# A change to a kernel

A Trainium2 kernel in Tile. Each change is traced through the code before it is run; then its result is given, and at the end why.

## The inputs

From the reference program:

~~~python
D_MODEL = 1024
BATCH = 1
SEQ = 1024
DEPTH = 1
SSD_EXPAND = 2
SSD_INNER = SSD_EXPAND * D_MODEL
SSD_HEAD_DIM = 64
SSD_HEADS = SSD_INNER // SSD_HEAD_DIM
SSD_GROUPS = 4
SSD_HEADS_PER_GROUP = SSD_HEADS // SSD_GROUPS
SSD_STATE = 128
SSD_CONV = 4
SSD_CHUNK = 128
SSD_CONV_DIM = SSD_INNER + 2 * SSD_GROUPS * SSD_STATE
POOL_WINDOWS = (2, 4, 8, 16)
POOL_GROUPS = len(POOL_WINDOWS)
POOL_WIDTH = D_MODEL
POOL_GROUP_DIM = POOL_WIDTH // POOL_GROUPS
FFN_HIDDEN = 2816
FFN_CONV = 3
N_BRANCHES = 2
N_MOD = 6
EPS = 1e-6
IN_WIDTH = SSD_INNER + SSD_CONV_DIM + SSD_HEADS + POOL_WIDTH + N_BRANCHES * D_MODEL
kernel_name = "hybrid_ssd_pool_convglu_adaln_block"
_first_inputs = setup_inputs
_narrow_inputs = setup_inputs
~~~

The reference program's inputs, by name, type and shape:

~~~text
x: float32 [1, 1024, 1024]
c: float32 [1, 1024]
w_ada: float32 [1, 1024, 6144]
b_ada: float32 [1, 6144]
g_norm1: float32 [1, 1024]
w_in: float32 [1, 1024, 8224]
ssd_conv_w: float32 [1, 4, 3072]
ssd_conv_b: float32 [1, 3072]
ssd_dt_bias: float32 [1, 32]
ssd_a_log: float32 [1, 32]
ssd_d: float32 [1, 32]
g_ssd_norm: float32 [1, 2048]
w_ssd_out: float32 [1, 2048, 1024]
w_pool_grp: float32 [1, 4, 256, 256]
pool_scale: float32 [1, 1024]
w_pool_out: float32 [1, 1024, 1024]
w_out: float32 [1, 1024, 1024]
g_norm2: float32 [1, 1024]
w_ffn_in: float32 [1, 1024, 5632]
ffn_conv_w: float32 [1, 3, 2816]
ffn_conv_b: float32 [1, 2816]
w_ffn_out: float32 [1, 2816, 1024]
g_final: float32 [1024]
~~~

## The kernel

This version passes the check below.

~~~python
from contextlib import ExitStack
import numpy as np
import concourse.bass as bass
import concourse.tile as tile
from concourse import mybir
from concourse._compat import with_exitstack
F32 = mybir.dt.float32
F32R = mybir.dt.float32r
AF = mybir.ActivationFunctionType
ALU = mybir.AluOpType
AX = mybir.AxisListType
PSUM = bass.MemoryType.PSUM
P = 128
S = 1024
T = 512
NC = 8
G = 4
EPS = 1e-6
FH = 2816
NH = FH // P
Z0, X0, B0, C0, DT0, PI0, GT0 = 0, 2048, 4096, 4608, 5120, 5152, 6176
DT_AFTER = 13
POUT_AT = (3, 7, 11, 15, 19, 23, 27, 30)
def in_pairs():
    out = []
    for g in range(4):
        out.append((("B", g), ("C", g)))
    for i in range(8):
        out.append((("xs", 2 * i), ("xs", 2 * i + 1)))
    for i in range(8):
        out.append((("z", 2 * i), ("z", 2 * i + 1)))
        if i % 2 == 0:
            out.append((("p", i), ("p", i + 1)))
    for i in range(8):
        out.append((("g", 2 * i), ("g", 2 * i + 1)))
    return out
def in_column(t):
    kind, i = t
    return {"z": Z0, "xs": X0, "B": B0, "C": C0, "p": PI0, "g": GT0}[kind] + i * P
PCOL = {}
_at = 0
for _n, _w in (("b_ada", 48), ("g1", 8), ("cw", 96), ("cb", 24), ("d", 16), ("gs", 16), ("ps", 8),
               ("g2", 8), ("fw", 66), ("fb", 22), ("gf", 8), ("dtb", 1)):
    PCOL[_n] = _at
    _at += _w
NPRM = _at
MOD = {"shift1": 0, "scale1": 8, "gate1": 16, "shift2": 24, "scale2": 32, "gate2": 40}
@with_exitstack
def block_kernel(ctx, tc, xT, crow, wada, prm_d, alog, w_in, w_dt, w_grp, w_pout, w_sout, w_out, w_fin, w_fout,
                 cst, outT):
    nc = tc.nc
    V, A, PL, PE = nc.vector, nc.scalar, nc.gpsimd, nc.tensor
    def dram(name, shape):
        return tc.dram_tile(shape, F32, name=name)
    xbc_d = dram("xbc_d", [24, P, S])
    z_d = dram("z_d", [16, P, S])
    pool_d = dram("pool_d", [8, P, S])
    gate_d = dram("gate_d", [16, P, S])
    dt_d = dram("dt_d", [32, S])
    row_d = dram("row_d", [NC, 32, P])
    dtp_d = dram("dtp_d", [P, 4, 256])
    y_d = dram("y_d", [16, P, S])
    mix_d = dram("mix_d", [8, P, S])
    m_d = dram("m_d", [8, P, S])
    h1_d = dram("h1_d", [8, P, S])
    hid_d = dram("hid_d", [NH, P, S])
    ffn_d = dram("ffn_d", [8, P, S])
    const = ctx.enter_context(tc.tile_pool(name="const", bufs=1))
    ident = const.tile([P, P], F32, name="ident")
    tri = const.tile([P, P], F32, name="tri")
    ones = const.tile([P, P], F32, name="ones")
    rcnt = const.tile([P, 16], F32, name="rcnt")
    prm = const.tile([P, NPRM], F32, name="prm")
    mod = const.tile([P, 48], F32, name="mod")
    gs1 = const.tile([P, 8], F32, name="gs1")
    gs2 = const.tile([P, 8], F32, name="gs2")
    eps = const.tile([P, 1], F32, name="eps")
    cond_stack = ExitStack()
    cond = cond_stack.enter_context(tc.tile_pool(name="condp", bufs=1, side="right")).tile([P, 1024], F32, name="cond")
    V.memset(eps, EPS)
    def pcol(name, i=0):
        c = PCOL[name] + i
        return prm[:, c:c + 1]
    def mcol(name, i):
        c = MOD[name] + i
        return mod[:, c:c + 1]
    wp = ctx.enter_context(tc.tile_pool(name="wp", bufs=1))
    def split(dst, src, lo_eng=None):
        A.copy(dst[:, 0], src)
        (lo_eng or V).tensor_tensor(dst[:, 1], src, dst[:, 0].bitcast(F32), op=ALU.subtract)
    def load_w(wd, half):
        raws = []
        for b in range(2):
            r = wp.tile([P, 2, half * P], F32, name="wr", tag="wr", bufs=3, padded_shape=[P, 2, T])
            nc.sync.dma_start(r, wd[:, 2 * b:2 * b + 2])
            raws.append(r)
        return {"21": raws[0][:, 0], "11": raws[0][:, 1], "12": raws[1][:, 0], "22": raws[1][:, 1]}
    def wform(src, n):
        t = wp.tile([P, 2, n], F32R, name="wf", tag="wf", bufs=9, padded_shape=[P, 2, T])
        split(t, src)
        return t
    def wsum(a, b, op, n):
        t = wp.tile([P, n], F32, name="wsum", tag="ws", bufs=4, padded_shape=[P, T])
        PL.tensor_tensor(t, a, b, op=op)
        return t
    class Forms:
        def __init__(self, n, tmp, alloc1, alloc2):
            self.n, self.tmp, self.alloc = n, tmp, (alloc1, alloc2)
            self.f = {}
            self.order = tuple(range(n))
        def put(self, which, name, j, src, eng=None):
            t = self.alloc[which](name, j)
            split(t, src, eng)
            self.f[name, j] = t
        def first(self, j, x1, b22, eng=None):
            eng = eng or V
            b11, b12 = x1[:, :T], x1[:, T:]
            t1, t2 = self.tmp(), self.tmp()
            eng.tensor_tensor(t1, b12, b11, op=ALU.subtract)
            self.put(0, "11", j, b11)
            eng.tensor_tensor(t2, b22, t1, op=ALU.subtract)
            self.put(0, "T2", j, t2)
            self.put(0, "T1", j, t1)
        def second(self, j, x1, x2):
            b11, b12, b21, b22 = x1[:, :T], x1[:, T:], x2[:, :T], x2[:, T:]
            t3 = self.tmp()
            PL.tensor_tensor(t3, b22, b12, op=ALU.subtract)
            self.put(1, "T3", j, t3)
            self.put(1, "21", j, b21)
            self.put(1, "22", j, b22)
            PL.tensor_tensor(b11, b21, b11, op=ALU.subtract)
            PL.tensor_tensor(b11, b11, t3, op=ALU.subtract)
            self.put(1, "T4", j, b11)
    def form_alloc(pool):
        return lambda name, j: pool.tile([P, 2, T], F32R, name=f"x{name}_{j}", tag=f"x{name}_{j}")
    def wino_pair(ps, tmp, cfp, wd, forms, kouter=False, hook=None, cbufs=4):
        half = forms.n
        n = half * P
        raw = load_w(wd, half)
        s1 = wsum(raw["21"], raw["22"], ALU.add, n)
        s2 = wsum(s1, raw["11"], ALU.subtract, n)
        s3 = wsum(raw["11"], raw["21"], ALU.subtract, n)
        s4 = wsum(raw["12"], s2, ALU.subtract, n)
        bx, bz, bw = (ps.tile([P, T], F32, name=m, tag="g", bufs=6) for m in ("bx", "bz", "bw"))
        def go(bank, a, x, start):
            w = wform(a, n)
            for i, k in enumerate(forms.order):
                one(bank, w, x, k, start and i == 0, i == half - 1)
        def one(bank, w, x, k, start, stop):
            for i, (wi, xi) in enumerate(((0, 0), (0, 1), (1, 0))):
                PE.matmul(bank, w[:, wi, k * P:(k + 1) * P], forms.f[x, k][:, xi], start=start and i == 0,
                          stop=stop and i == 2, skip_group_check=True)
        c1 = cfp.tile([P, S], F32, name="cf", tag="cf", bufs=cbufs)
        c2 = cfp.tile([P, S], F32, name="cf", tag="cf", bufs=cbufs)
        hook = hook or (lambda fi, h, c: None)
        p1, u2, cc = tmp(), tmp(), tmp()
        if kouter:
            ws = [(bx, wform(raw["11"], n), "11"), (bz, wform(s2, n), "T2"), (bw, wform(s1, n), "T1")]
            for i, k in enumerate(forms.order):
                for bank, w, x in ws:
                    one(bank, w, x, k, i == 0, i == half - 1)
            A.copy(p1, bx)
        else:
            go(bx, raw["11"], "11", True)
            A.copy(p1, bx)
            go(bz, s2, "T2", True)
        V.tensor_tensor(u2, bz, p1, op=ALU.add)
        if not kouter:
            go(bw, s1, "T1", True)
        V.tensor_tensor(cc, bw, p1, op=ALU.add)
        go(bz, s3, "T3", False)
        V.tensor_tensor(c2[:, T:], bz, cc, op=ALU.add)
        hook(1, 1, c2)
        go(bx, raw["12"], "21", False)
        A.copy(c1[:, :T], bx)
        hook(0, 0, c1)
        go(bw, s4, "22", False)
        V.tensor_tensor(c1[:, T:], bw, u2, op=ALU.add)
        hook(0, 1, c1)
        go(bz, raw["22"], "T4", False)
        V.tensor_tensor(c2[:, :T], bz, p1, op=ALU.add)
        hook(1, 0, c2)
        return c1, c2
    def expln_set():
        ins = A.preload_act_table_set("natural_log_exp_and_others")
        tc.keep_in_program_order(ins)
        return ins
    def pool(name, **kw):
        return tc.tile_pool(name=name, bufs=1, reuse_waits="tile", **kw)
    def hsl(h):
        return slice(h * T, (h + 1) * T)
    psm = ctx.enter_context(pool("psm", space=PSUM))
    psa_stack = ExitStack()
    psa = psa_stack.enter_context(pool("psa", space=PSUM))
    xpool_stack = ExitStack()
    xpool = xpool_stack.enter_context(pool("xpool", side="right"))
    KO = (0, 4, 1, 5, 2, 6, 3, 7)
    nc.sync.dma_start(cond, crow.partition_broadcast(P))
    nc.sync.dma_start(ones, cst[:, 2 * P:3 * P])
    xt = [None] * 8
    for k in KO:
        t = xpool.tile([P, S], F32, name=f"x{k}")
        nc.sync.dma_start(t, xT[k])
        xt[k] = t
    A.activation(cond, cond, AF.Silu)
    nc.sync.dma_start(prm, prm_d)
    def ada(pool_, f, **kw):
        wt = pool_.tile([P, 1024], F32, name="wa", **kw)
        nc.sync.dma_start(wt, wada[f])
        V.tensor_tensor_reduce(out=wt, in0=wt, in1=cond, scale=1.0, scalar=0.0, op0=ALU.mult, op1=ALU.add,
                               accum_out=mod[:, f:f + 1])
    with pool("adap") as adap:
        rstd1 = adap.tile([P, S], F32, name="rstd1")
        ss = [psm.tile([P, T], F32, name="ss", tag="m", bufs=2) for _ in range(2)]
        for i, k in enumerate(KO):
            sq = adap.tile([P, S], F32, name="sq", tag="sq", bufs=2)
            A.activation(sq, xt[k], AF.Square)
            for h in range(2):
                PE.matmul(ss[h], ones, sq[:, hsl(h)], start=i == 0, stop=i == 7)
        with tc.issue_after(expln_set().ins):
            for h in range(2):
                A.activation(rstd1[:, hsl(h)], ss[h], AF.Ln, bias=eps, scale=1.0 / 1024)
            A.activation(rstd1, rstd1, AF.Exp, scale=-0.5)
        wdt = adap.tile([P, 8, 32], F32, name="wdt", tag="wdt")
        nc.sync.dma_start(wdt, w_dt)
        dps = [psm.tile([P, T], F32, name="ss", tag="m", bufs=2) for _ in range(2)]
        for i, k in enumerate(KO):
            for f in (8 + k, k):
                ada(adap, f, tag="wa", bufs=6)
            V.tensor_tensor(mod[:, k:k + 1], mod[:, k:k + 1], pcol("b_ada", k), op=ALU.add)
            V.tensor_scalar(mod[:, 8 + k:9 + k], mod[:, 8 + k:9 + k], pcol("b_ada", 8 + k), 1.0, op0=ALU.add,
                            op1=ALU.add)
            V.tensor_tensor(gs1[:, k:k + 1], mod[:, 8 + k:9 + k], pcol("g1", k), op=ALU.mult)
            (V if i < 3 else PL).tensor_tensor(xt[k], xt[k], rstd1, op=ALU.mult)
            A.activation(xt[k], xt[k], AF.Identity, bias=mcol("shift1", k), scale=gs1[:, k:k + 1])
            for h in range(2):
                PE.matmul(dps[h][:32], wdt[:, k], xt[k][:, hsl(h)], start=i == 0, stop=i == 7)
        dtr = adap.tile([32, S], F32, name="dtr", tag="dtr")
        for h in range(2):
            A.activation(dtr[:, hsl(h)], dps[h][:32], AF.Identity, bias=pcol("dtb")[:32])
        nc.sync.dma_start(dt_d, dtr)
    nc.sync.dma_start(ident, cst[:, 0:P])
    nc.sync.dma_start(tri, cst[:, P:2 * P])
    nc.sync.dma_start(rcnt, cst[:, 3 * P:3 * P + 16])
    xf_stack = ExitStack()
    xf1 = xf_stack.enter_context(pool("xf1"))
    xf2 = xf_stack.enter_context(pool("xf2"))
    def xtmp():
        return wp.tile([P, T], F32, name="xtmp", tag="ws", bufs=4)
    forms = Forms(4, xtmp, form_alloc(xf1), form_alloc(xf2))
    for j in range(4):
        forms.first(j, xt[j], xt[j + 4][:, T:])
    for j in range(4):
        forms.second(j, xt[j], xt[j + 4])
    xpool_stack.close()
    cfp_stack = ExitStack()
    cfp = cfp_stack.enter_context(pool("cfp", side="right"))
    evp = cfp_stack.enter_context(pool("evp", side="right"))
    def acct():
        return cfp.tile([P, S], F32, name="acc", tag="acc", bufs=2)
    def evt():
        return evp.tile([P, T], F32, name="ev", tag="ev", bufs=4)
    def conv(dst, src, wname, bname, i, taps):
        A.activation(dst, src, AF.Identity, bias=pcol(bname, i), scale=pcol(wname, i * taps + taps - 1))
        for k in range(1, taps):
            V.scalar_tensor_tensor(out=dst[:, k:], in0=src[:, :S - k], scalar=pcol(wname, i * taps + taps - 1 - k),
                                   in1=dst[:, k:], op0=ALU.mult, op1=ALU.add)
    def in_epilogue(t, c):
        kind, i = t
        if kind in ("B", "C", "xs"):
            ct = i if kind == "xs" else (16 if kind == "B" else 20) + i
            sl = i if kind == "xs" else 16 + 2 * i + (kind == "C")
            o = acct()
            conv(o, c, "cw", "cb", ct, 4)
            A.activation(o, o, AF.Silu)
            nc.sync.dma_start(xbc_d[sl], o)
        elif kind == "z":
            A.activation(c, c, AF.Silu)
            nc.sync.dma_start(z_d[i], c)
        elif kind == "g":
            A.activation(c, c, AF.Sigmoid)
            nc.sync.dma_start(gate_d[i], c)
        else:
            w = 2 << (i // 2)
            cur, d = c, 1
            while d < w:
                o = acct()
                (PL if i % 2 else V).tensor_tensor(o[:, d:], cur[:, d:], cur[:, :S - d], op=ALU.add)
                V.tensor_copy(o[:, :d], cur[:, :d])
                cur, d = o, d * 2
            e = evp.tile([P, 16], F32, name="edge", tag="edge", bufs=1)
            V.tensor_tensor(e[:, :w - 1], cur[:, :w - 1], rcnt[:, :w - 1], op=ALU.mult)
            V.tensor_tensor(e[:, :w - 1], e[:, :w - 1], c[:, :w - 1], op=ALU.subtract)
            V.scalar_tensor_tensor(out=cur[:, w - 1:], in0=cur[:, w - 1:], scalar=1.0 / w, in1=c[:, w - 1:],
                                   op0=ALU.mult, op1=ALU.subtract)
            V.tensor_copy(cur[:, :w - 1], e[:, :w - 1])
            nc.sync.dma_start(pool_d[i], cur)
    def dt_chain():
        dtn = cfp.tile([P, S], F32, name="dtn", tag="acc", bufs=2)
        nc.sync.dma_start(dtn[:32], dt_d)
        w = cfp.tile([P, 4, 256], F32, name="dtw", tag="cf", bufs=4)
        o = cfp.tile([P, 4, 256], F32, name="dto", tag="cf", bufs=4)
        x, te, t2, dt = (w[:, i] for i in range(4))
        a2, ld, dd, ee = (o[:, i] for i in range(4))
        tp = psm.tile([P, NC, 32], F32, name="tp", tag="m", bufs=2)
        for c in range(NC):
            PE.transpose(tp[:, c], dtn[:32, c * P:(c + 1) * P], ident[:32, :32])
        V.tensor_copy(x, tp.rearrange("p c h -> p (c h)"))
        V.scalar_tensor_tensor(out=te, in0=x, scalar=-1.0, in1=x, op0=ALU.mult, op1=ALU.min)
        A.activation(te, te, AF.Exp)
        V.tensor_scalar(t2, te, 2.0, None, op0=ALU.add)
        V.reciprocal(t2, t2)
        V.tensor_tensor(te, te, t2, op=ALU.mult)
        V.tensor_tensor(t2, te, te, op=ALU.mult)
        V.tensor_scalar(dt, t2, 1.0 / 17, 1.0 / 15, op0=ALU.mult, op1=ALU.add)
        for k in (13, 11, 9, 7, 5, 3):
            V.tensor_tensor(dt, dt, t2, op=ALU.mult)
            V.tensor_scalar(dt, dt, 1.0 / k, None, op0=ALU.add)
        V.tensor_tensor(dt, dt, t2, op=ALU.mult)
        V.scalar_tensor_tensor(out=dt, in0=dt, scalar=1.0, in1=te, op0=ALU.add, op1=ALU.mult)
        V.tensor_scalar(x, x, 0.0, None, op0=ALU.max)
        V.scalar_tensor_tensor(out=dt, in0=dt, scalar=2.0, in1=x, op0=ALU.mult, op1=ALU.add)
        an = t2[:, :32]
        nc.sync.dma_start(an, alog.partition_broadcast(P))
        A.activation(an, an, AF.Exp)
        da = te
        V.scalar_tensor_tensor(out=da.rearrange("p (c h) -> p c h", h=32), in0=dt.rearrange("p (c h) -> p c h", h=32),
                               scalar=-1.0, in1=an[:, None, :].broadcast_to([P, NC, 32]), op0=ALU.mult, op1=ALU.mult)
        acum = x
        pa = psm.tile([P, 256], F32, name="pa", tag="m", bufs=2)
        PE.matmul(pa, tri, da, start=True, stop=True)
        V.tensor_copy(acum, pa)
        pt = psm.tile([P, 256], F32, name="pt", tag="m", bufs=2)
        PE.matmul(pt, ones, da, start=True, stop=True)
        V.tensor_tensor(dd, pt, acum, op=ALU.subtract)
        V.tensor_scalar(dd, dd, 0.0, None, op0=ALU.min)
        A.activation(dd, dd, AF.Exp)
        A.activation(ee, pt, AF.Exp)
        V.tensor_tensor(dd, dd, dt, op=ALU.mult)
        V.tensor_scalar(dt, dt, 1e-38, None, op0=ALU.max)
        A.activation(ld, dt, AF.Ln)
        V.tensor_tensor(a2, acum, ld, op=ALU.subtract)
        nc.sync.dma_start(dtp_d, o)
        rowt = cfp.tile([P, NC, P], F32, name="rowt", tag="acc", bufs=2)
        for h in range(2):
            pr = psm.tile([32, 4, P], F32, name="pr", tag="m", bufs=2)
            for c in range(4):
                cc = 4 * h + c
                PE.transpose(pr[:, c], acum[:, cc * 32:(cc + 1) * 32], ident)
            V.tensor_copy(rowt[:32, 4 * h:4 * h + 4], pr)
        nc.sync.dma_start(row_d.rearrange("c h l -> h c l"), rowt[:32])
    ada_left = list(range(16, 48))
    for n, (ta, tb) in enumerate(in_pairs()):
        c1, c2 = wino_pair(psa, evt, cfp, w_in[n], forms, kouter=n == 0)
        in_epilogue(ta, c1)
        in_epilogue(tb, c2)
        if n == DT_AFTER:
            dt_chain()
        if n >= 1:
            ada(wp, ada_left.pop(0), tag="wr", bufs=3)
        if n == 30:
            ada(wp, ada_left.pop(0), tag="wr", bufs=3)
    V.tensor_tensor(mod[:, 16:], mod[:, 16:], prm[:, PCOL["b_ada"] + 16:PCOL["b_ada"] + 48], op=ALU.add)
    V.scalar_tensor_tensor(out=gs2, in0=mod[:, 32:40], scalar=1.0, in1=prm[:, PCOL["g2"]:PCOL["g2"] + 8],
                           op0=ALU.add, op1=ALU.mult)
    cfp_stack.close()
    cond_stack.close()
    xf_stack.close()
    psa_stack.close()
    pb_stack = ExitStack()
    xp = pb_stack.enter_context(pool("xp"))
    ssd_stack = ExitStack()
    sp = ssd_stack.enter_context(pool("sp", side="right"))
    pss = ssd_stack.enter_context(pool("pss", space=PSUM))
    lnexp = expln_set()
    def expln(*a, **k):
        with tc.issue_after(lnexp.ins):
            A.activation(*a, **k)
    dtp = sp.tile([P, 4, 256], F32, name="dtp")
    nc.sync.dma_start(dtp, dtp_d)
    state = [sp.tile([P, T], F32, name=f"state{g}") for g in range(G)]
    def front(c, g):
        cs = slice(c * P, (c + 1) * P)
        hs = slice(c * 32 + g * 8, c * 32 + g * 8 + 8)
        xs = sp.tile([P, 4, P], F32, name="xs", bufs=3)
        nc.sync.dma_start(xs, xbc_d[4 * g:4 * g + 4, :, cs].rearrange("j p l -> p j l"))
        bc = sp.tile([P, 2, P], F32, name="bc", bufs=3)
        nc.sync.dma_start(bc, xbc_d[16 + 2 * g:18 + 2 * g, :, cs].rearrange("j p l -> p j l"))
        row = sp.tile([P, 8, P], F32, name="row", bufs=2)
        nc.sync.dma_start(row, row_d[c, 8 * g:8 * g + 8].partition_broadcast(P))
        zs = sp.tile([P, 4, P], F32, name="zs", bufs=3)
        nc.sync.dma_start(zs, z_d[4 * g:4 * g + 4, :, cs].rearrange("j p l -> p j l"))
        bt, ct = bc[:, 0], bc[:, 1]
        cb = pss.tile([P, 3, P], F32, name="cb", tag="cb", bufs=2)
        PE.matmul(cb[:, 0], bt, ct, start=True, stop=True)
        xtp = pss.tile([P, 8, 64], F32, name="xtp", tag="tr")
        xv = xtp.rearrange("p h d -> p (h d)")
        for j in range(4):
            PE.transpose(xv[:, j * P:(j + 1) * P], xs[:, j], ident)
        xk = sp.tile([P, 8, 64], F32, name="xk", bufs=2)
        A.copy(xk, xtp)
        cbm = sp.tile([P, P], F32, name="cbm", bufs=2)
        V.tensor_tensor(cbm, cb[:, 0], tri, op=ALU.mult)
        e = sp.tile([P, 8, P], F32, name="e", bufs=2)
        for h in range(8):
            q = c * 32 + g * 8 + h
            V.tensor_scalar(e[:, h], row[:, h], dtp[:, 0, q:q + 1], dtp[:, 1, q:q + 1], op0=ALU.subtract, op1=ALU.min)
        expln(e, e, AF.Exp)
        V.tensor_tensor(e, e, cbm[:, None, :].broadcast_to([P, 8, P]), op=ALU.mult)
        yd = pss.tile([P, 4, P], F32, name="yd", tag="yd")
        for h in range(8):
            o = 64 * (h % 2)
            PE.matmul(yd[o:o + 64, h // 2], xk[:, h], e[:, h], start=True, stop=True, skip_group_check=True)
        er = yo = None
        if c:
            er = sp.tile([P, 4, P], F32, name="er", bufs=2)
            rv = row.rearrange("p (j i) l -> p i j l", i=2)
            for i in range(2):
                expln(er[64 * i:64 * i + 64], rv[64 * i:64 * i + 64, i], AF.Exp)
            yo = pss.tile([P, 4, P], F32, name="yo", tag="yo")
            for j in range(4):
                PE.matmul(yo[:, j], state[g][:, j * P:(j + 1) * P], ct, start=True, stop=True, skip_group_check=True)
        if c < NC - 1:
            PE.transpose(cb[:, 1], bt, ident)
            bk = sp.tile([P, P], F32, name="bk", bufs=2)
            A.copy(bk, cb[:, 1])
            xde = sp.tile([P, 8, 64], F32, name="xde", bufs=2)
            PL.tensor_tensor(xde, xk, dtp[:, 2, hs][:, :, None].broadcast_to([P, 8, 64]), op=ALU.mult)
            sn = pss.tile([P, T], F32, name="sn", tag="sn")
            PE.matmul(sn, bk, xde.rearrange("p h d -> p (h d)"), start=True, stop=True)
            if c:
                sv = state[g].rearrange("p (h d) -> p h d", d=64)
                PL.tensor_tensor(sv, sv, dtp[:, 3, hs][:, :, None].broadcast_to([P, 8, 64]), op=ALU.mult)
                V.tensor_tensor(state[g], sn, state[g], op=ALU.add)
            else:
                A.copy(state[g], sn)
        return cs, g, xs, zs, cb, yd, yo, er
    def back(cs, g, xs, zs, cb, yd, yo, er):
        yv = sp.tile([P, 4, P], F32, name="yv", bufs=3)
        for j in range(4):
            V.scalar_tensor_tensor(out=yv[:, j], in0=xs[:, j], scalar=pcol("d", 4 * g + j), in1=yd[:, j],
                                   op0=ALU.mult, op1=ALU.add)
        if yo is not None:
            V.tensor_tensor(er, yo, er, op=ALU.mult)
            PL.tensor_tensor(yv, yv, er, op=ALU.add)
        PL.tensor_tensor(yv, yv, zs, op=ALU.mult)
        sq = sp.tile([P, 4, P], F32, name="sq", bufs=1)
        A.activation(sq, yv, AF.Square)
        for j in range(4):
            PE.matmul(cb[:, 2], ones, sq[:, j], start=j == 0, stop=j == 3, skip_group_check=True)
        rs = sp.tile([P, P], F32, name="rs", bufs=2)
        expln(rs, cb[:, 2], AF.Ln, bias=eps, scale=1.0 / 512)
        expln(rs, rs, AF.Exp, scale=-0.5)
        V.tensor_tensor(yv, yv, rs[:, None, :].broadcast_to([P, 4, P]), op=ALU.mult)
        nc.sync.dma_start(y_d[4 * g:4 * g + 4, :, cs].rearrange("j p l -> p j l"), yv)
    def half_tile():
        return wp.tile([P, T], F32, name="ht", tag="ws", bufs=4)
    def pool_gemms():
        pb = []
        for g in range(4):
            px = {}
            for k in range(2):
                raw = wp.tile([P, S], F32, name="wr", tag="wr", bufs=3)
                nc.sync.dma_start(raw, pool_d[2 * g + k])
                for h in range(2):
                    px[k, h] = wform(raw[:, hsl(h)], T)
            wr = wp.tile([P, T], F32, name="wr", tag="wr", bufs=3, padded_shape=[P, 2 * T])
            nc.sync.dma_start(wr, w_grp[g])
            wv = wform(wr, T).rearrange("p s (k f) -> p s k f", k=2)
            for f in range(2):
                o = xp.tile([P, 2, 2, T], F32R, name=f"pb{2 * g + f}", tag=f"pb{2 * g + f}")
                for h in range(2):
                    q = psm.tile([P, T], F32, name="q", tag="m", bufs=2)
                    n = 0
                    for k in range(2):
                        for wi, xi in ((0, 0), (0, 1), (1, 0)):
                            PE.matmul(q, wv[:, wi, k, f * P:(f + 1) * P], px[k, h][:, xi], start=n == 0, stop=n == 5)
                            n += 1
                    pf = half_tile()
                    A.mul(pf, q, pcol("ps", 2 * g + f))
                    split(o[:, h], pf)
                pb.append(o)
                yield
        for j in range(4):
            raw = load_w(w_pout[j], 4)
            wq = {k: wform(raw[k], T) for k in ("11", "12", "21", "22")}
            for f, lo, hi in ((j, "11", "12"), (j + 4, "21", "22")):
                for h in range(2):
                    gb = half_tile()
                    nc.sync.dma_start(gb, gate_d[8 + f, :, hsl(h)])
                    q = psm.tile([P, T], F32, name="q", tag="m", bufs=2)
                    n = 0
                    for k in range(8):
                        wt = wq[lo if k < 4 else hi]
                        ks = slice((k % 4) * P, (k % 4 + 1) * P)
                        for wi, xi in ((0, 0), (0, 1), (1, 0)):
                            PE.matmul(q, wt[:, wi, ks], pb[k][:, h, xi], start=n == 0, stop=n == 23)
                            n += 1
                    V.tensor_tensor(gb, q, gb, op=ALU.mult)
                    nc.sync.dma_start(mix_d[f, :, hsl(h)], gb)
                    yield
    work = pool_gemms()
    for _ in range(4):
        next(work)
    todo = [(c, g) for c in range(NC) for g in range(G)]
    pend = front(*todo[0])
    for _ in range(4):
        next(work)
    for n in range(32):
        nxt = front(*todo[n + 1]) if n < 31 else None
        back(*pend)
        pend = nxt
        if n in POUT_AT:
            next(work, None)
    ssd_stack.close()
    ps2 = ctx.enter_context(pool("ps2", space=PSUM))
    ev2 = ctx.enter_context(pool("ev2", side="right"))
    cf2 = ctx.enter_context(pool("cf2", side="right"))
    xg1 = ctx.enter_context(pool("xg1", side="right"))
    for _ in work:
        pass
    pb_stack.close()
    xg2 = ctx.enter_context(pool("xg2"))
    total = ev2.tile([P, S], F32, name="total")
    def cf():
        return cf2.tile([P, S], F32, name="cf", tag="cf", bufs=5)
    def hacc():
        return cf2.tile([P, T], F32, name="hacc", tag="hacc", bufs=2)
    def etmp():
        return ev2.tile([P, T], F32, name="etmp", tag="ev", bufs=4)
    def load_forms(src, pairs, fix=None, have=None):
        fm = Forms(len(pairs), etmp, form_alloc(xg1), form_alloc(xg2))
        have = have or {}
        for j, (ka, kb) in enumerate(pairs):
            if ka in have:
                fm.first(j, have[ka], have[kb][:, T:])
                continue
            x1 = cf()
            nc.sync.dma_start(x1, src[ka])
            b22 = etmp()
            nc.sync.dma_start(b22, src[kb, :, T:])
            if fix:
                fix(x1, ka)
                fix(b22, kb)
            fm.first(j, x1, b22)
        for j, (ka, kb) in enumerate(pairs):
            if ka in have:
                fm.second(j, have[ka], have[kb])
                continue
            x1, x2 = cf(), cf()
            nc.sync.dma_start(x1, src[ka])
            nc.sync.dma_start(x2, src[kb])
            if fix:
                fix(x1, ka)
                fix(x2, kb)
            fm.second(j, x1, x2)
        return fm
    def ygain(t, k):
        A.mul(t, t, pcol("gs", k))
    have = {}
    for pn in range(2):
        forms = load_forms(y_d, [(8 * pn + j, 8 * pn + 4 + j) for j in range(4)], fix=ygain)
        for j in range(4):
            def merge(fi, h, c):
                f = j + 4 * fi
                ga, mx = hacc(), hacc()
                nc.sync.dma_start(ga, gate_d[f, :, hsl(h)])
                nc.sync.dma_start(mx, (mix_d if pn == 0 else m_d)[f, :, hsl(h)])
                V.tensor_tensor(c[:, hsl(h)], c[:, hsl(h)], ga, op=ALU.mult)
                V.tensor_tensor(c[:, hsl(h)], c[:, hsl(h)], mx, op=ALU.add)
                if pn == 0 or j < 3:
                    nc.sync.dma_start(m_d[f, :, hsl(h)], c[:, hsl(h)])
            cs = wino_pair(ps2, etmp, cf2, w_sout[j, pn], forms, hook=merge, cbufs=5)
    have = {3: cs[0], 7: cs[1]}
    def sumsq(h, c, first):
        if first:
            A.activation(total[:, hsl(h)], c, AF.Square)
        else:
            q = hacc()
            A.activation(q, c, AF.Square)
            PL.tensor_tensor(total[:, hsl(h)], total[:, hsl(h)], q, op=ALU.add)
    def to_rstd(last):
        for h in (1, 0):
            q = psm.tile([P, T], F32, name="ss", tag="m", bufs=2)
            PE.matmul(q, ones, total[:, hsl(h)], start=True, stop=False)
            for i, t in enumerate(last[h]):
                s = hacc()
                A.activation(s, t, AF.Square)
                PE.matmul(q, ones, s, start=False, stop=i == len(last[h]) - 1)
            A.activation(total[:, hsl(h)], q, AF.Ln, bias=eps, scale=1.0 / 1024)
            A.activation(total[:, hsl(h)], total[:, hsl(h)], AF.Exp, scale=-0.5)
    forms = load_forms(m_d, [(j, j + 4) for j in range(4)], have=have)
    for j in range(4):
        def residual(fi, h, c):
            f = j + 4 * fi
            xr = hacc()
            nc.sync.dma_start(xr, xT[f, :, hsl(h)])
            V.scalar_tensor_tensor(out=c[:, hsl(h)], in0=c[:, hsl(h)], scalar=mcol("gate1", f), in1=xr, op0=ALU.mult,
                                   op1=ALU.add)
            nc.sync.dma_start(h1_d[f, :, hsl(h)], c[:, hsl(h)])
            if j < 3:
                sumsq(h, c[:, hsl(h)], j == 0 and ((fi == 1 and h == 1) or (fi == 0 and h == 0)))
        cs = wino_pair(ps2, etmp, cf2, w_out[j], forms, hook=residual, cbufs=5)
    to_rstd({h: [c[:, hsl(h)] for c in cs] for h in range(2)})
    forms = Forms(4, etmp, form_alloc(xg1), form_alloc(xg2))
    src = {}
    def norm2(j):
        t = []
        for i, k in enumerate((j, j + 4)):
            q = cs[i] if j == 3 else cf()
            if j < 3:
                nc.sync.dma_start(q, h1_d[k])
            for h in (1, 0):
                (V if (h == 1 or i == 0) else PL).tensor_tensor(q[:, hsl(h)], q[:, hsl(h)], total[:, hsl(h)],
                                                                op=ALU.mult)
                A.activation(q[:, hsl(h)], q[:, hsl(h)], AF.Identity, bias=mcol("shift2", k), scale=gs2[:, k:k + 1])
            t.append(q)
        src[j] = t
        forms.first(j, t[0], t[1][:, T:])
    norm2(3)
    for j in (0, 1, 2):
        norm2(j)
        jj = 3 if j == 0 else j - 1
        forms.second(jj, *src[jj])
    forms.second(2, *src[2])
    forms.order = (3, 0, 1, 2)
    for j in range(NH):
        val, gate = wino_pair(ps2, etmp, cf2, w_fin[j], forms, kouter=j == 0, cbufs=5)
        o = cf()
        conv(o, gate, "fw", "fb", j, 3)
        A.activation(o, o, AF.Silu)
        V.tensor_tensor(o, o, val, op=ALU.mult)
        nc.sync.dma_start(hid_d[j], o)
    panels = [list(range(0, 4)), list(range(4, 8)), list(range(8, 11))]
    for pn, kp in enumerate(panels):
        forms = load_forms(hid_d, [(2 * k, 2 * k + 1) for k in kp])
        keep = []
        for j in range(4):
            def outer(fi, h, c):
                f = j + 4 * fi
                ch = c[:, hsl(h)]
                if pn == 0:
                    nc.sync.dma_start(ffn_d[f, :, hsl(h)], ch)
                    return
                pr = hacc()
                nc.sync.dma_start(pr, ffn_d[f, :, hsl(h)])
                if pn == 1:
                    hr = hacc()
                    nc.sync.dma_start(hr, h1_d[f, :, hsl(h)])
                    V.tensor_tensor(ch, ch, pr, op=ALU.add)
                    V.scalar_tensor_tensor(out=ch, in0=ch, scalar=mcol("gate2", f), in1=hr, op0=ALU.mult, op1=ALU.add)
                    nc.sync.dma_start(ffn_d[f, :, hsl(h)], ch)
                    return
                V.scalar_tensor_tensor(out=ch, in0=ch, scalar=mcol("gate2", f), in1=pr, op0=ALU.mult, op1=ALU.add)
                if j < 3:
                    sumsq(h, ch, j == 0 and ((fi == 1 and h == 1) or (fi == 0 and h == 0)))
                    nc.sync.dma_start(ffn_d[f, :, hsl(h)], ch)
            cs = wino_pair(ps2, etmp, cf2, w_fout[j, :, 16 * P * pn:16 * P * pn + 4 * len(kp) * P].rearrange(
                "p (b n) -> p b n", b=4), forms, hook=outer, cbufs=5)
    to_rstd({h: [c[:, hsl(h)] for c in cs] for h in range(2)})
    for j in (3, 0, 1, 2):
        for i, f in enumerate((j, j + 4)):
            q = cs[i] if j == 3 else (xg1 if i == 0 else xg2).tile(
                [P, S], F32, name=f"fin{f}", tag=("x11_%d" if i == 0 else "x21_%d") % j)
            if j < 3:
                nc.sync.dma_start(q, ffn_d[f])
            for h in (1, 0):
                V.scalar_tensor_tensor(out=q[:, hsl(h)], in0=q[:, hsl(h)], scalar=pcol("gf", f), in1=total[:, hsl(h)],
                                       op0=ALU.mult, op1=ALU.mult)
            nc.sync.dma_start(outT[f], q)
def _cols(v, w=1):
    return v.reshape(-1, P, w).transpose(1, 0, 2).reshape(P, -1)
def _blocks(w, fpairs, kpairs):
    kt = w.reshape(-1, P, w.shape[1])
    k1 = [a for a, _ in kpairs]
    k2 = [b for _, b in kpairs]
    out = np.empty((len(fpairs), P, 4, len(kpairs), P), w.dtype)
    for n, (f1, f2) in enumerate(fpairs):
        for b, (ks, f) in enumerate(((k1, f2), (k1, f1), (k2, f1), (k2, f2))):
            out[n, :, b] = kt[ks, :, f:f + P].transpose(1, 0, 2)
    return out.reshape(len(fpairs), P, 4, -1)
def kernel(**inputs):
    import concourse.bacc as _bacc
    from concourse.bass_utils import run_bass_kernel_spmd as _run
    a = {k: np.asarray(v) for k, v in inputs.items()}
    l = {k: v[0] for k, v in a.items() if k not in ("x", "c", "g_final")}
    std = [(j, j + 4) for j in range(4)]
    fstd = [(j * P, (j + 4) * P) for j in range(4)]
    prm = np.zeros((P, NPRM), np.float32)
    for name, v in (
        ("b_ada", _cols(l["b_ada"])), ("g1", _cols(l["g_norm1"])), ("cw", _cols(l["ssd_conv_w"].T, 4)),
        ("cb", _cols(l["ssd_conv_b"])), ("d", _cols(np.repeat(l["ssd_d"], 64))), ("gs", _cols(l["g_ssd_norm"])),
        ("ps", _cols(l["pool_scale"])), ("g2", _cols(l["g_norm2"])), ("fw", _cols(l["ffn_conv_w"].T, 3)),
        ("fb", _cols(l["ffn_conv_b"])), ("gf", _cols(a["g_final"])),
    ):
        prm[:, PCOL[name]:PCOL[name] + v.shape[1]] = v
    prm[:32, PCOL["dtb"]] = l["ssd_dt_bias"]
    cst = np.zeros((P, 3 * P + 16), np.float32)
    cst[:, :P] = np.eye(P)
    cst[:, P:2 * P] = np.triu(np.ones((P, P)))
    cst[:, 2 * P:3 * P] = 1.0
    cst[:, 3 * P:] = 1.0 / np.arange(1, 17, dtype=np.float32)
    fout = np.concatenate(
        [_blocks(l["w_ffn_out"], fstd, [(2 * k, 2 * k + 1) for k in ks]).reshape(4, P, -1)
         for ks in (range(0, 4), range(4, 8), range(8, 11))], axis=2)
    arrays = {
        "xT": np.ascontiguousarray(a["x"][0].T).reshape(8, P, S),
        "crow": a["c"][0],
        "wada": np.ascontiguousarray(l["w_ada"].T).reshape(48, P, 1024),
        "prm": prm,
        "alog": l["ssd_a_log"],
        "w_in": _blocks(l["w_in"], [(in_column(p), in_column(q)) for p, q in in_pairs()], std),
        "w_dt": np.ascontiguousarray(l["w_in"][:, DT0:DT0 + 32].reshape(8, P, 32).transpose(1, 0, 2)),
        "w_grp": np.ascontiguousarray(l["w_pool_grp"].reshape(4, 2, P, 256).transpose(0, 2, 1, 3)).reshape(4, P, T),
        "w_pout": _blocks(l["w_pool_out"], fstd, std),
        "w_sout": np.stack([_blocks(l["w_ssd_out"], fstd, [(8 * p + j, 8 * p + 4 + j) for j in range(4)])
                            for p in range(2)], axis=1),
        "w_out": _blocks(l["w_out"], fstd, std),
        "w_fin": _blocks(l["w_ffn_in"], [(j * P, FH + j * P) for j in range(NH)], std),
        "w_fout": fout,
        "cst": cst,
    }
    nc = _bacc.Bacc("TRN2", target_bir_lowering=False, num_devices=1)
    feed, args = {}, []
    for name, v in arrays.items():
        feed[f"in_{name}_dram"] = np.ascontiguousarray(v)
        args.append(nc.dram_tensor(f"in_{name}_dram", v.shape, F32, kind="ExternalInput").ap())
    args.append(nc.dram_tensor("out_0_dram", (8, P, S), F32, kind="ExternalOutput").ap())
    with tile.TileContext(nc) as tc:
        block_kernel(tc, *args)
    r = _run(nc, [feed], core_ids=[0])
    got = r.results[0]["out_0_dram"]
    return np.ascontiguousarray(np.asarray(got).reshape(1024, S).T).reshape(1, S, 1024)
~~~

## The check

Each version is built for the chip and then run in the instruction-level simulator with its race detector on. The run must end, and the outputs must be finite and agree with the reference within bounds. A version can fail by a data race, a semaphore race, a deadlock, NaN or inf, wrong values, a read of memory that it has not written, or a refusal by the build. The simulator fills memory that was never written with NaN and refuses most reads of bytes that still belong to an earlier tile. Tile gives a tile its slot at its first write; tiles of one tag take their slots in the order in which the code first writes them, while other ready work may be reordered; a deadlock over slots is found when the kernel is built.

## Change 1, to the kernel above

~~~diff
--- before.py
+++ after.py
@@ -19,6 +19,7 @@
 FH = 2816
 NH = FH // P
 Z0, X0, B0, C0, DT0, PI0, GT0 = 0, 2048, 4096, 4608, 5120, 5152, 6176
+BIG = 3e38
 DT_AFTER = 13
 POUT_AT = (3, 7, 11, 15, 19, 23, 27, 30)
 def in_pairs():
@@ -121,16 +122,18 @@
             eng.tensor_tensor(t2, b22, t1, op=ALU.subtract)
             self.put(0, "T2", j, t2)
             self.put(0, "T1", j, t1)
-        def second(self, j, x1, x2):
-            b11, b12, b21, b22 = x1[:, :T], x1[:, T:], x2[:, :T], x2[:, T:]
-            t3 = self.tmp()
-            PL.tensor_tensor(t3, b22, b12, op=ALU.subtract)
+        def second(self, j, x2):
+            b21, b22 = x2[:, :T], x2[:, T:]
+            f11, ft2 = self.f["11", j].bitcast(F32), self.f["T2", j].bitcast(F32)
+            t2, t3, t4 = self.tmp(), self.tmp(), self.tmp()
+            PL.tensor_tensor(t2, ft2[:, 0], ft2[:, 1], op=ALU.add)
+            PL.tensor_tensor(t3, t2, f11[:, 0], op=ALU.subtract)
+            PL.tensor_tensor(t3, t3, f11[:, 1], op=ALU.subtract)
             self.put(1, "T3", j, t3)
             self.put(1, "21", j, b21)
             self.put(1, "22", j, b22)
-            PL.tensor_tensor(b11, b21, b11, op=ALU.subtract)
-            PL.tensor_tensor(b11, b11, t3, op=ALU.subtract)
-            self.put(1, "T4", j, b11)
+            PL.tensor_tensor(t4, b21, t2, op=ALU.subtract)
+            self.put(1, "T4", j, t4)
     def form_alloc(pool):
         return lambda name, j: pool.tile([P, 2, T], F32R, name=f"x{name}_{j}", tag=f"x{name}_{j}")
     def wino_pair(ps, tmp, cfp, wd, forms, kouter=False, hook=None, cbufs=4):
@@ -181,6 +184,15 @@
         V.tensor_tensor(c2[:, :T], bz, p1, op=ALU.add)
         hook(1, 0, c2)
         return c1, c2
+    def newton(r, ms, tmp):
+        V.scalar_tensor_tensor(out=tmp, in0=ms, scalar=-0.5, in1=r, op0=ALU.mult, op1=ALU.mult)
+        V.tensor_tensor(tmp, tmp, r, op=ALU.mult)
+        V.scalar_tensor_tensor(out=r, in0=tmp, scalar=1.5, in1=r, op0=ALU.add, op1=ALU.mult)
+    def rsqrt(r, ss, n, ms, tmp, act):
+        act(ms, ss, AF.Identity, bias=eps, scale=1.0 / n)
+        act(r, ms, AF.Ln)
+        act(r, r, AF.Exp, scale=-0.5)
+        newton(r, ms, tmp)
     def expln_set():
         ins = A.preload_act_table_set("natural_log_exp_and_others")
         tc.keep_in_program_order(ins)
@@ -219,8 +231,8 @@
                 PE.matmul(ss[h], ones, sq[:, hsl(h)], start=i == 0, stop=i == 7)
         with tc.issue_after(expln_set().ins):
             for h in range(2):
-                A.activation(rstd1[:, hsl(h)], ss[h], AF.Ln, bias=eps, scale=1.0 / 1024)
-            A.activation(rstd1, rstd1, AF.Exp, scale=-0.5)
+                ms = adap.tile([P, 2, T], F32, name="ms", tag="sq", bufs=2)
+                rsqrt(rstd1[:, hsl(h)], ss[h], 1024, ms[:, 0], ms[:, 1], A.activation)
         wdt = adap.tile([P, 8, 32], F32, name="wdt", tag="wdt")
         nc.sync.dma_start(wdt, w_dt)
         dps = [psm.tile([P, T], F32, name="ss", tag="m", bufs=2) for _ in range(2)]
@@ -251,7 +263,7 @@
     for j in range(4):
         forms.first(j, xt[j], xt[j + 4][:, T:])
     for j in range(4):
-        forms.second(j, xt[j], xt[j + 4])
+        forms.second(j, xt[j + 4])
     xpool_stack.close()
     cfp_stack = ExitStack()
     cfp = cfp_stack.enter_context(pool("cfp", side="right"))
@@ -339,7 +351,7 @@
         V.tensor_tensor(dd, dd, dt, op=ALU.mult)
         V.tensor_scalar(dt, dt, 1e-38, None, op0=ALU.max)
         A.activation(ld, dt, AF.Ln)
-        V.tensor_tensor(a2, acum, ld, op=ALU.subtract)
+        V.tensor_tensor(a2, ld, acum, op=ALU.subtract)
         nc.sync.dma_start(dtp_d, o)
         rowt = cfp.tile([P, NC, P], F32, name="rowt", tag="acc", bufs=2)
         for h in range(2):
@@ -391,7 +403,7 @@
         zs = sp.tile([P, 4, P], F32, name="zs", bufs=3)
         nc.sync.dma_start(zs, z_d[4 * g:4 * g + 4, :, cs].rearrange("j p l -> p j l"))
         bt, ct = bc[:, 0], bc[:, 1]
-        cb = pss.tile([P, 3, P], F32, name="cb", tag="cb", bufs=2)
+        cb = pss.tile([P, 2, P], F32, name="cb", tag="cb")
         PE.matmul(cb[:, 0], bt, ct, start=True, stop=True)
         xtp = pss.tile([P, 8, 64], F32, name="xtp", tag="tr")
         xv = xtp.rearrange("p h d -> p (h d)")
@@ -404,9 +416,9 @@
         e = sp.tile([P, 8, P], F32, name="e", bufs=2)
         for h in range(8):
             q = c * 32 + g * 8 + h
-            V.tensor_scalar(e[:, h], row[:, h], dtp[:, 0, q:q + 1], dtp[:, 1, q:q + 1], op0=ALU.subtract, op1=ALU.min)
-        expln(e, e, AF.Exp)
-        V.tensor_tensor(e, e, cbm[:, None, :].broadcast_to([P, 8, P]), op=ALU.mult)
+            expln(e[:, h], row[:, h], AF.Exp, bias=dtp[:, 0, q:q + 1])
+        V.scalar_tensor_tensor(out=e, in0=e, scalar=BIG, in1=cbm[:, None, :].broadcast_to([P, 8, P]), op0=ALU.min,
+                               op1=ALU.mult)
         yd = pss.tile([P, 4, P], F32, name="yd", tag="yd")
         for h in range(8):
             o = 64 * (h % 2)
@@ -434,9 +446,9 @@
                 V.tensor_tensor(state[g], sn, state[g], op=ALU.add)
             else:
                 A.copy(state[g], sn)
-        return cs, g, xs, zs, cb, yd, yo, er
-    def back(cs, g, xs, zs, cb, yd, yo, er):
-        yv = sp.tile([P, 4, P], F32, name="yv", bufs=3)
+        return g, xs, zs, yd, yo, er
+    def back(ms, g, xs, zs, yd, yo, er):
+        yv = sp.tile([P, 4, P], F32, name="yv", bufs=6)
         for j in range(4):
             V.scalar_tensor_tensor(out=yv[:, j], in0=xs[:, j], scalar=pcol("d", 4 * g + j), in1=yd[:, j],
                                    op0=ALU.mult, op1=ALU.add)
@@ -447,12 +459,15 @@
         sq = sp.tile([P, 4, P], F32, name="sq", bufs=1)
         A.activation(sq, yv, AF.Square)
         for j in range(4):
-            PE.matmul(cb[:, 2], ones, sq[:, j], start=j == 0, stop=j == 3, skip_group_check=True)
-        rs = sp.tile([P, P], F32, name="rs", bufs=2)
-        expln(rs, cb[:, 2], AF.Ln, bias=eps, scale=1.0 / 512)
-        expln(rs, rs, AF.Exp, scale=-0.5)
-        V.tensor_tensor(yv, yv, rs[:, None, :].broadcast_to([P, 4, P]), op=ALU.mult)
-        nc.sync.dma_start(y_d[4 * g:4 * g + 4, :, cs].rearrange("j p l -> p j l"), yv)
+            PE.matmul(ms[:, g], ones, sq[:, j], start=j == 0, stop=j == 3, skip_group_check=True)
+        return yv
+    def finish(c, ms, yvs):
+        cs = slice(c * P, (c + 1) * P)
+        m, r, t = (sp.tile([P, 4, P], F32, name=n, bufs=1) for n in ("nm", "nr", "nt"))
+        rsqrt(r, ms, 512, m, t, expln)
+        for g in range(G):
+            V.tensor_tensor(yvs[g], yvs[g], r[:, g, None, :].broadcast_to([P, 4, P]), op=ALU.mult)
+            nc.sync.dma_start(y_d[4 * g:4 * g + 4, :, cs].rearrange("j p l -> p j l"), yvs[g])
     def half_tile():
         return wp.tile([P, T], F32, name="ht", tag="ws", bufs=4)
     def pool_gemms():
@@ -508,8 +523,13 @@
         next(work)
     for n in range(32):
         nxt = front(*todo[n + 1]) if n < 31 else None
-        back(*pend)
+        if n % 4 == 0:
+            ms = pss.tile([P, 4, P], F32, name="ms", tag="ms")
+            yvs = []
+        yvs.append(back(ms, *pend))
         pend = nxt
+        if n % 4 == 3:
+            finish(n // 4, ms, yvs)
         if n in POUT_AT:
             next(work, None)
     ssd_stack.close()
@@ -545,15 +565,13 @@
             fm.first(j, x1, b22)
         for j, (ka, kb) in enumerate(pairs):
             if ka in have:
-                fm.second(j, have[ka], have[kb])
+                fm.second(j, have[kb])
                 continue
-            x1, x2 = cf(), cf()
-            nc.sync.dma_start(x1, src[ka])
+            x2 = cf()
             nc.sync.dma_start(x2, src[kb])
             if fix:
-                fix(x1, ka)
                 fix(x2, kb)
-            fm.second(j, x1, x2)
+            fm.second(j, x2)
         return fm
     def ygain(t, k):
         A.mul(t, t, pcol("gs", k))
@@ -587,8 +605,7 @@
                 s = hacc()
                 A.activation(s, t, AF.Square)
                 PE.matmul(q, ones, s, start=False, stop=i == len(last[h]) - 1)
-            A.activation(total[:, hsl(h)], q, AF.Ln, bias=eps, scale=1.0 / 1024)
-            A.activation(total[:, hsl(h)], total[:, hsl(h)], AF.Exp, scale=-0.5)
+            rsqrt(total[:, hsl(h)], q, 1024, hacc(), hacc(), A.activation)
     forms = load_forms(m_d, [(j, j + 4) for j in range(4)], have=have)
     for j in range(4):
         def residual(fi, h, c):
@@ -621,8 +638,8 @@
     for j in (0, 1, 2):
         norm2(j)
         jj = 3 if j == 0 else j - 1
-        forms.second(jj, *src[jj])
-    forms.second(2, *src[2])
+        forms.second(jj, src[jj][1])
+    forms.second(2, src[2][1])
     forms.order = (3, 0, 1, 2)
     for j in range(NH):
         val, gate = wino_pair(ps2, etmp, cf2, w_fin[j], forms, kouter=j == 0, cbufs=5)
~~~

### Trace

1. The diff, hunk by hunk.
- `BIG = 3e38`: a new constant.
- `Forms.second`: drops `x1`, rebuilds T2, T3, T4 from the forms "11" and "T2"; three `tmp()` tiles (tag "ws" or "ev", 4 slots).
- `newton`, `rsqrt`: new helpers, three activations and three VectorE ops.
- `rstd1`: `ms` [P, 2, T] under tag "sq", 2 slots.
- The call sites of `forms.second` (four hunks) pass only the second tile.
- `a2` becomes `ld - acum`.
- `cb` shrinks to [P, 2, P], one slot.
- `e`: eight Exp with `bias=dtp[:, 0, q]`, then `min` with BIG and multiply by `cbm`; the clamp against `dtp[:, 1]` before Exp is gone.
- `back`: `yv` gets 6 slots, sums go to `ms[:, g]`; the new `finish` uses `nm`, `nr`, `nt`.
- Main loop: PSUM tile `ms` [P, 4, P], tag "ms", one per chunk.
- `to_rstd`: `rsqrt` with two `hacc()` tiles.

2. Algebra of `second`. `first` forms T1 = b12 - b11 and T2 = b22 - T1 = b22 - b12 + b11. New t3 = T2 - b11 = b22 - b12, as before. New t4 = b21 - T2 = b21 - b11 - (b22 - b12), equal to the old `b11` result. The high and low halves sum back to the source up to the rounding of the low half. Forms "11" and "T2" are written by `put` in `first(j)`, which precedes `second(j)` at every site, `norm2(3)` included. All operands are SBUF, legal for GpSimd.

3. Slots of `tmp` in `second`. Does `t4` wait on something that needs `t4`? Three tiles live of four slots. `t2` is last read by `PL.tensor_tensor(t4, b21, t2)`. In `load_forms` the first loop holds `b22`, `t1`, `t2` per trip, all released by that trip's reads. In the `norm2` sequence `first` takes two and `second` three, one after another, and each group's readers depend only on earlier tiles. No cycle forms. Tag "cf" pressure only falls, since `x1` is no longer loaded or read.

4. `rsqrt` sites. `ms` = ss/n + eps, r = exp(-0.5·ln ms), then r·(1.5 - 0.5·ms·r²): the Newton step is right. In `adap`, [P, 2, T] fp32 is 4096 bytes, the size of `sq`; both slots are free once the matmuls into `ss` finish. In `to_rstd`, `ms` and `tmp` take both "hacc" slots; the preceding `s` tiles are read by matmuls into `q`, which `ms` needs anyway. `total[:, hsl(h)]` is overwritten after the matmul that reads it. These sites close.

5. PSUM banks in the scan. `psm` tag "m": 2. `pss` before: cb 2, tr, yd, yo, sn = 6. After: cb 1, tr, yd, yo, sn, ms = 6; `ms` is 4·128·4 = 2048 bytes, one bank. The total stays at 8.

6. One slot for `cb`. Its readers `cbm` and `bk` both lie inside `front`; `back` no longer touches it. `front(n+1)` takes the slot after `A.copy(bk, cb[:, 1])` of trip n, which depends on nothing later.

7. Four groups in the `ms` bank. Does `start=j == 0` for g = 1 spoil g = 0? The Trainium skill, "PSUM — Partial Sum Buffer", states that a first matmul clears the written-bits over the bank but leaves the data, and TensorE matmuls complete in program order. Group 0 ends at n = 0 before group 1 begins at n = 1; no later matmul adds to its columns. All 512 columns are written by n = 3, when `finish` reads them. At n = 4 the new `ms` waits for the Identity activation of `finish(0)`, whose inputs are complete. Four `yv` are live per chunk against 6 slots.

8. SBUF in the scan. `yv` grows 3·2048 = 6144 bytes, `nm`, `nr`, `nt` add 6144, `rs` frees 1024: +11264. Before: `wp` wr 3·4096 + wf 9·4096 + ws 4·2048 = 57344; `xp` 8·8192 = 65536; `sp` dtp 4096, state 8192, xs 6144, bc 3072, row 8192, zs 6144, xk 4096, cbm 1024, e 8192, er 4096, bk 1024, xde 4096, yv 6144, sq 2048, rs 1024 = 67584; `const` about 3300. The sum is about 193800, now about 205000, under roughly 208 KiB = 212992 by near 8000 bytes.

9. The decay matrix. Old: min(row - (acum - ld), ld), then Exp; the argument never exceeded ln dt, so the result was at most dt. New: exp(row + (ld - acum_s)), with partition s and column l, so the argument is acum_l - acum_s + ln dt_s. For l ≥ s it is the same value as before, as `da` ≤ 0 makes `acum` fall. For l < s, the half that `tri` masks, acum_l - acum_s is positive: the sum of dt·exp(a_log) over the steps between l and s. For s = 127, l = 0 this is 127 steps. fp32 Exp overflows near 88.7, which needs a mean dt·|A| of about 0.7 per step. `setup_inputs` is not printed, so the ranges of `ssd_a_log` and `ssd_dt_bias` are left out. With |A| of several units up to about 16 and dt near 0.05 to 0.1 or above, one of the 32 heads in one of 8 chunks passes 88.7. The change itself adds `BIG` and the `min` for exactly this case, so the code expects it to occur.

10. What follows the overflow. `expln(e[:, h], row[:, h], AF.Exp, bias=...)` writes +inf into `e` in SBUF at those masked positions. The next line computes min(inf, 3e38) = 3e38, times `cbm`, which is `cb[:, 0]·tri` = 0 there, giving 0, so the product is finite and the matmul into `yd` sees correct values. Had Exp returned NaN, the `min` might not remove it; on a finite argument beyond the table's high threshold the Trainium skill does not say what Exp returns. The inf does exist in a written tile between the two instructions: an inf on the way. `bias=dtp[:, 0, q:q + 1]` is a [P, 1] fp32 SBUF operand written by the DMA from `dtp_d`, legal for ScalarE.

11. Weighing. Slots, banks, space, algebra and operands close in steps 2 to 8; Tile orders the new accesses. The one open place is the unclamped Exp of steps 9 and 10. If the inputs keep the masked exponent under 88.7, or if only final values count, the `min` with `BIG` closes it and the version passes. If the exponent overflows, an inf is written to `e` on every schedule, as early as the first chunk with a fast-decaying head. The forecast is an inf on the way, with a pass as the second possibility.

Verdict before the run: it produces NaN or inf (chance of passing: 40 in 100).

### Result

The version produced NaN or inf.

~~~text
NonfiniteError: dt.float32@row_5319_set:[[1024, 128], [1, 128]]_acted has 6080 nonfinite elements, 37.109375%
~~~

## Trying a fix

Steps 9 and 10 found this fault. The `row` view is one head's 128 × 128 input to `expln`; 6080 of its 16384 outputs, 37.109375%, are nonfinite. The repair must lower masked arguments before Exp, which one masking addition over all heads does, keeping the bias form.

~~~diff
--- before.py
+++ after.py
@@ -391,4 +391,6 @@
     dtp = sp.tile([P, 4, 256], F32, name="dtp")
     nc.sync.dma_start(dtp, dtp_d)
+    mneg = sp.tile([P, P], F32, name="mneg")
+    V.tensor_scalar(mneg, tri, 1.0, BIG, op0=ALU.subtract, op1=ALU.mult)
     state = [sp.tile([P, T], F32, name=f"state{g}") for g in range(G)]
     def front(c, g):
@@ -415,9 +417,9 @@
         V.tensor_tensor(cbm, cb[:, 0], tri, op=ALU.mult)
         e = sp.tile([P, 8, P], F32, name="e", bufs=2)
+        V.tensor_tensor(e, row, mneg[:, None, :].broadcast_to([P, 8, P]), op=ALU.add)
         for h in range(8):
             q = c * 32 + g * 8 + h
-            expln(e[:, h], row[:, h], AF.Exp, bias=dtp[:, 0, q:q + 1])
-        V.scalar_tensor_tensor(out=e, in0=e, scalar=BIG, in1=cbm[:, None, :].broadcast_to([P, 8, P]), op0=ALU.min,
-                               op1=ALU.mult)
+            expln(e[:, h], e[:, h], AF.Exp, bias=dtp[:, 0, q:q + 1])
+        V.tensor_tensor(e, e, cbm[:, None, :].broadcast_to([P, 8, P]), op=ALU.mult)
         yd = pss.tile([P, 4, P], F32, name="yd", tag="yd")
         for h in range(8):
~~~

`mneg` is exactly 0 where `tri` is 1 and -3e38 elsewhere, so kept arguments are unchanged and masked ones give Exp 0. The sums stay finite, since `row` and the bias are tiny beside 3e38. `row` stays intact for `er`. `mneg` adds 512 bytes per partition to `sp`, against about 8000 free. The main remaining risk is a second fault in the later `finish` or `to_rstd` code, which the stop may have hidden; a pass is likely. Chance of passing: 87 in 100.

The patched version passed the check.

The run confirms that masked arguments lowered before Exp remove the nonfinite results, and that nothing else in the change fails the check; the patched version was not run on a chip. The patch cures the fault and keeps the bias form. It gives up `min` with `BIG`, and the eight Exp of a trip now wait for one addition over `e`. Clamping each head's argument against `dtp[:, 1, q:q + 1]` before Exp would also serve.

## Why change 1 failed

The rule that decides the case comes from the message: a nonfinite activation result is refused at once, before `min` with `BIG` runs. In the passing kernel `op1=ALU.min` against `dtp[:, 1, q:q + 1]` protected Exp, holding its argument at or below ln dt.

By the code, min(inf, `BIG`) times a zero of `cbm` is 0, so likely only the checker objects. The Trainium skill, "ScalarE activation tables: per-element evaluation and per-set limits", sends such arguments to a saturation cubic.

The trace in hindsight. Steps 9 and 10 decided it: the unclamped exponent in the masked half and the inf from Exp ahead of `min`.

Step 1's "(four hunks)" is false: the five calls of `second` lie in three hunks. Step 3 says that `x1` is no longer loaded; only the second loop of `load_forms` drops that load, and the first loop still has it, which leaves its conclusion standing. Step 6 lets every trip release `cb` by the copy into `bk`; in the last chunk `if c < NC - 1` skips that copy, and the read into `cbm` is the last, which changes nothing in its conclusion. The sums of steps 5 and 8 recount correctly.

Step 9 rested on the unprinted `setup_inputs` and guessed the ranges of dt and |A|. The nonfinite elements settle that the overflow occurs, likely at a decay well above the 0.7 per step needed. The message settles step 11's doubt "if only final values count": intermediate values count. Step 10's clause on what the Trainium skill says of a finite argument beyond the high threshold is false: the page named above sends it to the high saturation cubic. What value that cubic gives for Exp on a chip is not shown by the run. The trace named no second fault, and the pass of the patched version shows none.

To carry over. When a change moves a clamp from before an Exp to after it, bound the argument over the whole tile, including positions that a later mask zeroes. An inf from the activation fails this check even if the next instruction would remove it.
